# Adaptive-modulation sums moved from per-unit TensorE matmuls to VectorE block transpose and reduce, with two batched fold matmuls

A Trainium2 kernel in raw Bass, reviewed for correctness before it was run.

## The reference

~~~python
import math
import jax, jax.numpy as jnp
from jax import lax
import numpy as np
D_MODEL = 1024
BATCH = 1
SEQ = 512
DEPTH = 1
D_MIX = D_MODEL
D_POOL = D_MIX // 2
POOL_WINDOWS = (2, 4, 8, 16)
N_POOL_GROUPS = len(POOL_WINDOWS)
POOL_GROUP = D_POOL // N_POOL_GROUPS
D_GMLP = D_MIX - D_POOL
N_GMLP_HEADS = 8
GMLP_HEAD = D_GMLP // N_GMLP_HEADS
CHUNK = 128
D_FF = 2816
N_SUB = 3
N_MOD = 3
EPS = 1e-6
HALF_STEP = 0.5
kernel_name = "hybrid_pool_gmlp_macaron_adaln"
def rms_norm(x, g):
    xf = x.astype(jnp.float32)
    r = lax.rsqrt(jnp.mean(xf * xf, axis=-1, keepdims=True) + EPS)
    return (xf * r).astype(x.dtype) * g
def layer_norm(x, g, b):
    xf = x.astype(jnp.float32)
    mu = jnp.mean(xf, axis=-1, keepdims=True)
    var = jnp.mean(jnp.square(xf - mu), axis=-1, keepdims=True)
    return ((xf - mu) * lax.rsqrt(var + EPS)).astype(x.dtype) * g + b
def modulate(h, shift, scale):
    return h * (1.0 + scale[:, None, :]) + shift[:, None, :]
def swiglu(h, w_in, w_out):
    gu = h @ w_in
    g, u = jnp.split(gu, 2, axis=-1)
    return (jax.nn.silu(g) * u) @ w_out
def causal_multiscale_pool(xp, w_pool, pool_scale):
    B, S, _ = xp.shape
    xg = xp.reshape(B, S, N_POOL_GROUPS, POOL_GROUP)
    xf = xg.astype(jnp.float32)
    cs = jnp.cumsum(xf, axis=1)
    pos = jnp.arange(S, dtype=jnp.int32)
    outs = []
    for i, w in enumerate(POOL_WINDOWS):
        c_i = cs[:, :, i]
        c_prev = jnp.pad(c_i[:, :-w], ((0, 0), (w, 0), (0, 0)))
        cnt = jnp.minimum(pos + 1, w).astype(jnp.float32)[None, :, None]
        outs.append((c_i - c_prev) / cnt - xf[:, :, i])
    pooled = jnp.stack(outs, axis=2).astype(xp.dtype)
    mixed = jnp.einsum('bsgc,gcd->bsgd', pooled, w_pool)
    return mixed.reshape(B, S, D_POOL) * pool_scale
def chunked_spatial_gating(zb, ln_g, ln_b, w_spatial, b_spatial):
    B, S, _ = zb.shape
    z = jax.nn.gelu(zb)
    u, v = jnp.split(z, 2, axis=-1)
    v = layer_norm(v, ln_g, ln_b)
    vc = v.reshape(B, S // CHUNK, CHUNK, N_GMLP_HEADS, GMLP_HEAD)
    mask = jnp.tril(jnp.ones((CHUNK, CHUNK), dtype=bool))
    ws = jnp.where(mask[None], w_spatial, jnp.zeros((), w_spatial.dtype))
    sv = jnp.einsum('hts,bnshc->bnthc', ws, vc)
    sv = sv + jnp.transpose(b_spatial)[None, None, :, :, None]
    return u * sv.reshape(B, S, D_GMLP)
def setup_inputs(seed: int = 0) -> dict:
    key = jax.random.key(seed)
    ks = jax.random.split(key, 24)
    f32 = jnp.float32
    L, D = DEPTH, D_MODEL
    def nrm(k, shape, fan_in):
        return jax.random.normal(k, shape, f32) * (fan_in ** -0.5)
    def gain(k, shape):
        return 1.0 + 0.05 * jax.random.normal(k, shape, f32)
    return {
        "x": jax.random.normal(ks[0], (BATCH, SEQ, D), f32),
        "c": jax.random.normal(ks[1], (BATCH, D), f32),
        "w_ada": nrm(ks[2], (L, D, N_SUB * N_MOD * D), D),
        "b_ada": 0.02 * jax.random.normal(ks[3], (L, N_SUB * N_MOD * D), f32),
        "norm_ffn1_g": gain(ks[4], (L, D)),
        "ffn1_w_in": nrm(ks[5], (L, D, 2 * D_FF), D),
        "ffn1_w_out": nrm(ks[6], (L, D_FF, D), D_FF),
        "norm_mix_g": gain(ks[7], (L, D)),
        "w_mix_in": nrm(ks[8], (L, D, D_POOL + 2 * D_GMLP), D),
        "w_pool": nrm(ks[9], (L, N_POOL_GROUPS, POOL_GROUP, POOL_GROUP), POOL_GROUP),
        "pool_scale": gain(ks[10], (L, D_POOL)),
        "gmlp_ln_g": gain(ks[11], (L, D_GMLP)),
        "gmlp_ln_b": 0.02 * jax.random.normal(ks[12], (L, D_GMLP), f32),
        "w_spatial": nrm(ks[13], (L, N_GMLP_HEADS, CHUNK, CHUNK), CHUNK),
        "b_spatial": gain(ks[14], (L, N_GMLP_HEADS, CHUNK)),
        "w_mix_out": nrm(ks[15], (L, D_MIX, D), D_MIX),
        "norm_ffn2_g": gain(ks[16], (L, D)),
        "ffn2_w_in": nrm(ks[17], (L, D, 2 * D_FF), D),
        "ffn2_w_out": nrm(ks[18], (L, D_FF, D), D_FF),
        "norm_final_g": gain(ks[19], (D,)),
    }
def reference(x, c, w_ada, b_ada, norm_ffn1_g, ffn1_w_in, ffn1_w_out,
              norm_mix_g, w_mix_in, w_pool, pool_scale, gmlp_ln_g, gmlp_ln_b,
              w_spatial, b_spatial, w_mix_out, norm_ffn2_g, ffn2_w_in, ffn2_w_out,
              norm_final_g):
    B = x.shape[0]
    c_act = jax.nn.silu(c)
    for l in range(DEPTH):
        mod = (c_act @ w_ada[l] + b_ada[l]).reshape(B, N_SUB, N_MOD, D_MODEL)
        h = modulate(rms_norm(x, norm_ffn1_g[l]), mod[:, 0, 0], mod[:, 0, 1])
        x = x + HALF_STEP * mod[:, 0, 2][:, None, :] * swiglu(h, ffn1_w_in[l], ffn1_w_out[l])
        h = modulate(rms_norm(x, norm_mix_g[l]), mod[:, 1, 0], mod[:, 1, 1])
        proj = h @ w_mix_in[l]
        xa = proj[..., :D_POOL]
        zb = proj[..., D_POOL:]
        ya = causal_multiscale_pool(xa, w_pool[l], pool_scale[l])
        yb = chunked_spatial_gating(zb, gmlp_ln_g[l], gmlp_ln_b[l], w_spatial[l], b_spatial[l])
        mix = jnp.concatenate([ya, yb], axis=-1) @ w_mix_out[l]
        x = x + mod[:, 1, 2][:, None, :] * mix
        h = modulate(rms_norm(x, norm_ffn2_g[l]), mod[:, 2, 0], mod[:, 2, 1])
        x = x + HALF_STEP * mod[:, 2, 2][:, None, :] * swiglu(h, ffn2_w_in[l], ffn2_w_out[l])
    return rms_norm(x, norm_final_g)
_drawn_inputs = setup_inputs
def setup_inputs(seed=0):
    import zlib
    import numpy as np
    out = dict(_drawn_inputs(seed))
    spreads = {}
    factors = {'norm_ffn1_g': 2.728,
     'pool_scale': 2.871,
     'gmlp_ln_g': 4.97,
     'gmlp_ln_b': 27.477,
     'b_spatial': 3.495,
     'norm_ffn2_g': 3.579}
    for name, (base, spread) in spreads.items():
        noise = np.random.default_rng([zlib.crc32(name.encode()), seed]).standard_normal(out[name].shape)
        drawn = base * np.exp(spread * noise) if base else spread * noise
        out[name] = __import__('jax').numpy.asarray(drawn.astype(out[name].dtype))
    for name, factor in factors.items():
        out[name] = (out[name] * factor).astype(out[name].dtype)
    return out
~~~

## The kernel before

This version passed the check below.

Parts that the change does not touch are left out, as marked.

~~~python
from contextlib import ExitStack
import concourse.bass as bass
from concourse import mybir
P = 128
F32 = mybir.dt.float32
F32R = mybir.dt.float32r
ALU = mybir.AluOpType
ACT = mybir.ActivationFunctionType
EPS = 1e-6
HALF_STEP = 0.5
POOL_WINDOWS = (2, 4, 8, 16)
PAD = max(POOL_WINDOWS)
def build_program(nc, x, c, w_ada, b_ada, norm_ffn1_g, ffn1_w_in, ffn1_w_out, norm_mix_g, w_mix_in,
                  w_pool, pool_scale, gmlp_ln_g, gmlp_ln_b, w_spatial, b_spatial, w_mix_out,
                  norm_ffn2_g, ffn2_w_in, ffn2_w_out, norm_final_g, out):
    T, D = x.shape[1], x.shape[2]
    F = ffn1_w_out.shape[1]
    HEADS = w_spatial.shape[1]
    HC = D // 2 // HEADS
    KD, KF, KH = D // P, F // P, D // 2 // P
    NT = T // P
    NMOD = w_ada.shape[2] // P
    TILES = 2 * KD
    KC = KF // 2
    FULL, HALF = TILES * P, KC * P
    UP1 = 0
    DOWN1 = UP1 + KF
    MIXIN = DOWN1 + 2 * KD
    MIXOUT = MIXIN + 2 + KD // 2
    UP2 = MIXOUT + KD // 2
    DOWN2 = UP2 + KF
    END = DOWN2 + 2 * KD
    assert T == 512 and KF % 2 == 0 and D == 1024 and HEADS * HC == D // 2 and HC == 64
    FIRST = 2 * KD
    UNIT = 2 * P
    UNITS = (NMOD - FIRST) // 2
    assert KF < UNITS <= KF + KD and (UNITS - KF) % 2 == 0
    KA = KD // 2
    LAG = 2
    KV = 5
    rows, at = {}, 0
    for name, n in (("b_ada", NMOD), ("g1", KD), ("gmix", KD), ("g2", KD), ("gfin", KD),
                    ("pool_scale", KH), ("c", KD)):
        rows[name] = at
        at += n
    NV = at
    ctx = ExitStack()
    with ctx:
        def sb(name, shape, dt=F32, scope=ctx):
            return scope.enter_context(nc.sbuf_tensor(name, shape, dt))
        def sem(name):
            return ctx.enter_context(nc.semaphore(name))
        xT = sb("xT", [P, KD, T])
        w_raw = sb("w_raw", [P, 2, FULL])
        w_hi = sb("w_hi", [P, 2, FULL], F32R)
        w_lo = sb("w_lo", [P, 2, FULL], F32R)
        ada_raw = sb("ada_raw", [P, 2, KA, UNIT])
        ada_acc = sb("ada_acc", [P, 2, UNIT])
        work = sb("work", [P, 3, T])
        ident = sb("ident", [P, P])
        ones = sb("ones", [P, P])
        vcol = sb("vcol", [P, NV])
        c_act = sb("c_act", [P, KD])
        mod = sb("mod", [P, NMOD])
        gs = sb("gs", [P, 3, KD])
        half_gate = sb("half_gate", [P, 2, KD])
        small = sb("small", [P, 64])
        with ExitStack() as over_h:
            vrow = sb("vrow", [P, P], F32, over_h)
        with ExitStack() as over_h:
            out_tok = sb("out_tok", [P, NT, D], F32, over_h)
        h_hi = sb("h_hi", [P, KD, T], F32R)
        h_lo = sb("h_lo", [P, KD, T], F32R)
        with ExitStack() as over_a:
            ada_first = sb("ada_first", [P, KD, 2, KD, P], F32, over_a)
            acc_first = sb("acc_first", [P, KD, 2, P], F32, over_a)
# ... lines 77 to 93 left out
        ps = ctx.enter_context(nc.psum_tensor("ps", [P, 8, T], F32))
        SUM, MOD = 6, 7
        MOD_ODD = 5
# ... lines 97 to 195 left out
        def _(sp):
            def raw_free(chunk):
                if not (isinstance(chunk, int) and chunk < 2):
                    sp.wait_ge(lo_ready, chunk - 1)
            def load_pair(w, j, s, chunk):
                raw_free(chunk)
                for g in range(2):
                    sp.dma_start(pair_view(w_raw, s)[:, g], up_w(w)[:, :, g, bass.ds(j * P, P)])\
                      .then_inc(raw_full[s], 16)
            def load_two(w, col, s, chunk):
                raw_free(chunk)
                for g in range(2):
                    sp.dma_start(pair_view(w_raw, s)[:, g], kpn(w)[:, :, col + g * P:col + (g + 1) * P])\
                      .then_inc(raw_full[s], 16)
            def load_v(w, kq, s, chunk):
                raw_free(chunk)
                for g in range(2):
                    k0 = kq * 4 + 2 * g
                    sp.dma_start(v_view(w_raw, s)[:, 2 * g:2 * g + 2],
                                 kpn(w)[:, k0:k0 + 2, 2 * KH * P:3 * KH * P]).then_inc(raw_full[s], 16)
            def load_down(w, m, s, chunk):
                raw_free(chunk)
                for g, (k0, k1) in enumerate(((0, KC // 2), (KC // 2, KC))):
                    sp.dma_start(half_view(w_raw, s)[:, k0:k1], down_w(w)[:, s, k0:k1, bass.ds(m * P, P)])\
                      .then_inc(raw_full[s], 16)
            def load_ada(u):
                for s in range(2):
                    if not (isinstance(u, int) and u == 0):
                        sp.wait_ge(ada_link, u * KD - KA * (1 - s))
                    sp.dma_start(ada_raw[:, s], w_ada_v[:, s * KA:(s + 1) * KA,
                                                        bass.ds(u * UNIT + FIRST * P, UNIT)])\
                      .then_inc(ada_full[s], 16)
            def load_vec(name, v):
                n = v.shape[-1] // P
                sp.dma_start(vrow[rows[name]:rows[name] + n, :], v.rearrange("a (k p) -> (a k) p", p=P))\
                  .then_inc(vec_full, 16)
            def load_first(k):
                for sec in range(2):
                    sp.dma_start(ada_first[:, k, sec], w_ada_v[:, :, (sec * KD + k) * P:(sec * KD + k + 1) * P])\
                      .then_inc(first_full[k], 16)
            def load_x(t):
                sp.dma_start(x_tok[:, t, :], x[0, t * P:(t + 1) * P, :]).then_inc(x_full[t], 16)
            load_x(0)
            load_vec("c", c)
# ... lines 240 to 273 left out
            for q in range(2):
                load_two(w_mix_in, q * UNIT, q, MIXIN + 2 + q)
            sp.wait_ge(chunk_done, MIXIN)
            sp.dma_start(ws_raw[:], w_spatial[0].rearrange("h t s -> t h s")).then_inc(ws_full, 16)
            sp.dma_start(wp[:], w_pool[0].rearrange("g c d -> c g d")).then_inc(mix_full, 16)
            sp.dma_start(ln_g[:], gmlp_ln_g.to_broadcast([P, KH * P])).then_inc(mix_full, 16)
            sp.dma_start(ln_b[:], gmlp_ln_b.to_broadcast([P, KH * P])).then_inc(mix_full, 16)
            for h in range(HEADS):
                sp.dma_start(bias_t[(h % 2) * HC:(h % 2 + 1) * HC, h // 2, :],
# ... lines 283 to 293 left out
            for t in (0, 1, 2, 3):
                if t == 1:
                    sp.wait_ge(y_out_act, 1)
                else:
                    sp.wait_ge(y_out_dve, max(t, 1))
                sp.dma_start(out[0, t * P:(t + 1) * P, :], out_tok[:, t, :]).then_inc(out_full, 16)
            sp.wait_ge(out_full, 16 * NT)
        @block.gpsimd
        def _(pool):
            nc.gpsimd.memset(ident[:], 0.0).then_inc(consts, 1)
            pool.wait_ge(consts, 1)
            nc.gpsimd.affine_select(out=ident[:], in_=ident[:], compare_op=ALU.not_equal, fill=1.0,
                                    base=0, pattern=[[-1, P]], channel_multiplier=1).then_inc(consts, 1)
            nc.gpsimd.memset(minus_half, -0.5).then_inc(consts, 1)
            pool.wait_ge(chunk_done, MIXIN)
            nc.gpsimd.memset(xa[:, :, 0:PAD], 0.0).then_inc(pads, 1)
            nc.gpsimd.memset(window[:, :, 0:PAD], 0.0).then_inc(pads, 1)
            pool.wait_ge(ws_full, 16)
            nc.gpsimd.affine_select(out=ws_raw[:], in_=ws_raw[:], compare_op=ALU.is_ge, fill=0.0,
                                    base=0, pattern=[[0, HEADS], [-1, P]], channel_multiplier=1)\
                .then_inc(ws_masked, 1)
            pool.wait_ge(ln_stat, NT)
            nc.gpsimd.tensor_scalar(rstd_in, mv[:, :, 1], EPS, 0.0, ALU.add, ALU.add).then_inc(ln_eps, 1)
            pool.wait_ge(ln_eps, 1)
            pool.wait_ge(consts, 3)
            nc.gpsimd.tensor_tensor(rstd, rstd_in, minus_half, ALU.pow).then_inc(ln_rstd, 1)
            link = 0
# ... lines 321 to 341 left out
        def _(act):
# ... lines 343 to 353 left out
            def root(n):
                act.wait_ge(sum_done, n)
                nc.scalar.activation(r_tok, ps[:, SUM if n < 3 else MOD, 0:NT], ACT.Sqrt, bias=eps_col,
                                     scale=1.0 / D).then_inc(root_ready, 1)
            act.wait_ge(dve_const, 2)
            for t in range(NT):
                act.wait_ge(x_full[t], 16)
# ... lines 361 to 364 left out
            act.wait_ge(vcol_ready, 1)
            nc.scalar.activation(c_act[:], vcol[:, rows["c"]:rows["c"] + KD], ACT.Silu).then_inc(cact_ready, 1)
            act.wait_ge(x_sq, NT)
            nc.scalar.activation(r_tok, sum_tok, ACT.Sqrt, bias=eps_col, scale=1.0 / D).then_inc(root_ready, 1)
# ... lines 369 to 374 left out
            def up_step(j, jn, s, n_next, nxt):
# ... lines 376 to 380 left out
                act.wait_ge(prod_ready, jn + 1)
                nc.scalar.copy(a_hi[:, bass.ds(j, 1), :], work[:, 1:2, :]).then_inc(a_hi_ready, 1)
            def up(base, nth):
                for j in range(2):
                    up_step(j, j + nth * KF, j, FULL, (base + j + 2, base // 2 + 1))
# ... lines 386 to 389 left out
                for s in range(2):
                    j = KF - 2 + s
                    up_step(j, j + nth * KF, s, HALF, (base + j + 2, (base + j + 2) // 2))
            def square(m, x_count, added):
                act.wait_ge(x_new, x_count + 1)
                act.wait_ge(sq_added, added)
                src = xT[:, m, :] if isinstance(m, int) else xT[:, bass.ds(m, 1), :]
                dst = work[:, 0, :] if isinstance(m, int) else work[:, 0:1, :]
                nc.scalar.activation(dst, src, ACT.Square).then_inc(sq_ready, 1)
            def copy_out(m):
                act.wait_ge(out_T, m + 1)
                src = ps[:, SUM, :].rearrange("p (t f) -> p t f", t=NT)
                nc.scalar.copy(out_tok[:, :, bass.ds(m * P, P)], src).then_inc(out_copied, 1)
            def down(base, x_count, sq_count, last):
                nc.scalar.activation(dummy, ones[:, 0:1], ACT.Sqrt)
                with act.Fori(0, KD - 1) as m:
# ... lines 406 to 468 left out
        def _(dve):
# ... lines 470 to 482 left out
            def scale_block(n, count0, k):
                if k >= 2:
                    dve.wait_ge(h_ready, count0 + k - 1)
                nc.vector.scalar_tensor_tensor(work[:, k % 2, :], xT[:, k, :], gs[:, n, k:k + 1],
                                               ps[:, SUM, :], ALU.mult, ALU.mult).then_inc(scaled, 1)
            def lo_block(count0, shift_section, k):
                dve.wait_ge(h_hi_ready, count0 + k + 1)
                nc.vector.scalar_tensor_tensor(
                    h_lo[:, k, :], work[:, k % 2, :], mod_col(shift_section, k),
                    h_hi[:, k, :].bitcast(F32), ALU.add, ALU.subtract).then_inc(h_ready, 1)
            def norm(n, count0, shift_section):
                dve.wait_ge(r_spread, n + 1)
                for k in range(KD):
                    scale_block(n, count0, k)
                    if k >= 1:
                        lo_block(count0, shift_section, k - 1)
                lo_block(count0, shift_section, KD - 1)
            def gains(n, name, scale_section):
                nc.vector.scalar_tensor_tensor(
                    gs[:, n, :], mod[:, scale_section * KD:(scale_section + 1) * KD], 1.0,
                    vcol[:, rows[name]:rows[name] + KD], ALU.add, ALU.mult).then_inc(mod_ready, 1)
            def take_mod(c0, c1, n):
                nc.vector.tensor_tensor(mod[:, c0:c1], ps[:, MOD, c0:c1],
                                        vcol[:, rows["b_ada"] + c0:rows["b_ada"] + c1], ALU.add)\
                    .then_inc(mod_link, 1)
                dve.wait_ge(mod_link, n)
            def ada_unit(u, s_acc):
                if not (isinstance(u, int) and u < 2):
                    dve.wait_ge(ada_summed, u - 1)
                for k in range(KD):
                    if k % KA == 0:
                        dve.wait_ge(ada_full[k // KA], u * 16 + 16)
                    w = ada_raw[:, k // KA, k % KA, :]
                    if k == 0:
                        ins = nc.vector.tensor_scalar(ada_acc[:, s_acc, :], w, c_act[:, 0:1], None, ALU.mult)
                    else:
                        dve.wait_ge(ada_link, u * KD + k)
                        ins = nc.vector.scalar_tensor_tensor(ada_acc[:, s_acc, :], w, c_act[:, k:k + 1],
                                                             ada_acc[:, s_acc, :], ALU.mult, ALU.add)
                    ins.then_inc(ada_link, 1)
            def up_step(j, jn, s, base, n_next, ada):
                if ada:
                    ada_unit(j, s)
                dve.wait_ge(silu_ready, jn + 1)
                if not (isinstance(jn, int) and jn == 0):
                    dve.wait_ge(a_ready, jn)
                nc.vector.tensor_tensor(work[:, 1, :], work[:, 0, :], ps[:, 2 * s + 1, :], ALU.mult)\
                    .then_inc(prod_ready, 1)
                split_lo(s, n_next, j + (base + 2))
                dve.wait_ge(a_hi_ready, jn + 1)
                if isinstance(j, int):
                    dst, prod, hi = a_lo[:, j, :], work[:, 1, :], a_hi[:, j, :]
                else:
                    dst, prod, hi = a_lo[:, bass.ds(j, 1), :], work[:, 1:2, :], a_hi[:, bass.ds(j, 1), :]
                nc.vector.tensor_tensor(dst, prod, hi.bitcast(F32), ALU.subtract).then_inc(a_ready, 1)
            def up(base, nth, ada):
                if ada:
                    for s in range(2):
                        up_step(s, s, s, base, FULL, ada)
# ... lines 542 to 544 left out
                for s in range(2):
                    j = KF - 2 + s
                    up_step(j, j + nth * KF, s, base, HALF, ada)
            def update(m, n_mm, bank, gate, x_dst):
                dve.wait_ge(chunk_done, n_mm)
                nc.vector.scalar_tensor_tensor(x_dst, ps[:, bank:bank + 1, :], gate, x_dst,
                                               ALU.mult, ALU.add).then_inc(x_new, 1)
            def add_squares(sq_n):
                dve.wait_ge(sq_ready, sq_n)
                nc.vector.tensor_tensor(work[:, 1, :], work[:, 1, :], work[:, 0, :], ALU.add)\
                    .then_inc(sq_added, 1)
            def final_gain(m, x_count):
                dve.wait_ge(x_new, x_count + 1)
                if not (isinstance(m, int) and m == 0):
                    dve.wait_ge(out_T, m)
                if isinstance(m, int):
                    src, g = xT[:, m, :], vec("gfin", m)
                else:
                    src, g = xT[:, bass.ds(m, 1), :], vcol[:, bass.ds(m + rows["gfin"], 1)]
                dst = work[:, 2, :] if isinstance(m, int) else work[:, 2:3, :]
                nc.vector.tensor_scalar(dst, src, g, None, ALU.mult).then_inc(yg_scaled, 1)
            def down(base, x_count, sq_count, gate_n, ada, last):
                dve.wait_ge(a_ready, (gate_n + 1) * KF)
                nc.vector.memset(work[:, 1, :], 0.0).then_inc(sq_added, 1)
                def block_of(m, bank, unit):
                    if unit is not None:
                        ada_unit(*unit)
                    if isinstance(m, int):
                        gate, x_dst = half_gate[:, gate_n, m:m + 1], xT[:, m:m + 1, :]
                    else:
                        gate, x_dst = half_gate[:, gate_n, bass.ds(m, 1)], xT[:, bass.ds(m, 1), :]
                    if not (isinstance(m, int) and m == KD - 1):
                        for s in range(2):
                            split_lo(s, HALF, m * 2 + (base + 2 + s))
                    elif not last:
                        split_lo(0, FULL, base + 2 * KD)
                    update(m, m * 2 + (base + 2), bank, gate, x_dst)
                    if last:
                        final_gain(m, m + x_count)
                    if not (isinstance(m, int) and m == KD - 1):
                        add_squares(m + (sq_count + 1))
                pairs = (UNITS - KF) // 2 if ada else KD // 2 - 1
                if last:
                    for q in range(2):
                        block_of(q, 4 + q, None)
                with dve.Fori(1 if last else 0, pairs) as i:
                    for q in range(2):
                        block_of(i * 2 + q, 4 + q, (i * 2 + (q + KF), q) if ada else None)
                for m in range(2 * pairs, KD):
                    block_of(m, 4 + m % 2, None)
            nc.vector.memset(ones[:], 1.0).then_inc(dve_const, 1)
            nc.vector.memset(eps_col, EPS).then_inc(dve_const, 1)
            for t in range(PAD):
                nc.vector.memset(inv_count[:, t:t + 1], 1.0 / (t + 1)).then_inc(dve_const, 1)
            dve.wait_ge(dve_const, 2 + PAD)
            dve.wait_ge(vec_T, 1)
            nc.vector.tensor_copy(vcol[:], ps[:, SUM, 0:NV]).then_inc(vcol_ready, 1)
            for k in range(0, KD, 2):
                dve.wait_ge(x_T, k + 1)
                nc.vector.tensor_copy(xT[:, k, :], ps[:, k % 4, :]).then_inc(x_even, 1)
            dve.wait_ge(cact_ready, 1)
            def first_sum(k):
                dve.wait_ge(first_full[k], 32)
                for q in range(KV):
                    w, acc = ada_first[:, k, :, q, :], acc_first[:, k]
                    if q == 0:
                        ins = nc.vector.tensor_scalar(acc, w, c_act[:, 0:1], None, ALU.mult)
                    else:
                        dve.wait_ge(first_step, k * KV + q)
                        ins = nc.vector.scalar_tensor_tensor(acc, w, c_act[:, q:q + 1], acc,
                                                             ALU.mult, ALU.add)
                    ins.then_inc(first_step, 1)
            def first_block(k):
# ... lines 618 to 624 left out
                nc.vector.scalar_tensor_tensor(gs[:, 0, k:k + 1], mod_col(1, k), 1.0, vec("g1", k),
                                               ALU.add, ALU.mult).then_inc(first_gain, 1)
                dve.wait_ge(first_gain, k + 1)
                scale_block(0, 0, k)
            first_sum(0)
            dve.wait_ge(consts, 2)
            diagonal(0)
            split_lo(0, FULL, 0)
            first_sum(1)
            split_lo(1, FULL, 1)
            dve.wait_ge(r_spread, 1)
            dve.wait_ge(x_even, KD // 2)
            dve.wait_ge(x_odd, KD // 2)
            first_block(0)
            for k in range(2, KD):
                first_sum(k)
                first_block(k - 1)
                lo_block(0, 0, k - 2)
            first_block(KD - 1)
            lo_block(0, 0, KD - 2)
            lo_block(0, 0, KD - 1)
            up(UP1, 0, True)
            dve.wait_ge(ada_summed, KF - 1)
            take_mod(FIRST, FIRST + 2 * (KF - 1), 1)
            nc.vector.tensor_scalar(half_gate[:, 0, :], mod[:, 2 * KD:3 * KD], HALF_STEP, None, ALU.mult)\
                .then_inc(mod_ready, 1)
            dve.wait_ge(mod_ready, 1)
            down(DOWN1, 0, 0, 0, True, False)
            dve.wait_ge(ada_summed, UNITS)
            take_mod(FIRST + 2 * (KF - 1), NMOD, 2)
            gains(1, "gmix", 4)
            gains(2, "g2", 7)
            nc.vector.tensor_scalar(half_gate[:, 1, :], mod[:, 8 * KD:9 * KD], HALF_STEP, None, ALU.mult)\
                .then_inc(mod_ready, 1)
            dve.wait_ge(mod_ready, 4)
            diagonal(1)
            norm(1, KD, 3)
            split_lo(1, FULL, MIXIN + 1)
            for s in range(2):
                split_lo(s, FULL, MIXIN + 2 + s)
            for t in range(NT):
                dve.wait_ge(v_gelu, t + 1)
                nc.vector.bn_stats(stats[:, t, :], v_tok[:, t, :]).then_inc(ln_link, 1)
# ... lines 668 to 671 left out
            for t in range(NT):
                nc.vector.tensor_scalar(v_tok[:, t, :], v_tok[:, t, :], mv[:, t, 0:1], rstd[:, t:t + 1],
                                        ALU.subtract, ALU.mult).then_inc(ln_link, 1)
            dve.wait_ge(mix_full, 16 * (3 + HEADS))
            for t in range(NT):
                dve.wait_ge(ln_link, NT + t + 1)
                nc.vector.tensor_tensor(v_tok[:, t, :], v_tok[:, t, :], ln_g[:], ALU.mult).then_inc(ln_link, 1)
            for t in range(NT):
                dve.wait_ge(ln_link, 2 * NT + t + 1)
                nc.vector.tensor_tensor(v_tok[:, t, :], v_tok[:, t, :], ln_b[:], ALU.add).then_inc(vn_ready, 1)
            split_lo(0, FULL, MIXIN + 4)
            for g, w in enumerate(POOL_WINDOWS):
# ... lines 684 to 702 left out
            for g in range(KH):
# ... lines 704 to 707 left out
                b3 = bias_t[:, g:g + 1, :].to_broadcast([P, NT, P])
                nc.vector.tensor_tensor(v3, sv3, b3, ALU.add).then_inc(gate_link, 1)
                dve.wait_ge(gate_link, g + 1)
                nc.vector.tensor_tensor(pooled[:, g, :], pooled[:, g, :], u_gelu[:, g, :], ALU.mult)\
# ... lines 712 to 742 left out
        def _(pe):
            def product(dst, w_h, w_l, a_h, a_l, start, stop):
                nc.tensor.matmul(dst, w_h, a_h, start=start, stop=False)
                nc.tensor.matmul(dst, w_h, a_l, start=False, stop=False)
                return nc.tensor.matmul(dst, w_l, a_h, start=False, stop=stop)
            def pair(s, number, banks, src_hi, src_lo, wait_k=None):
                pe.wait_ge(lo_ready, number + 1)
                hi, lo = pair_view(w_hi, s), pair_view(w_lo, s)
                for k in range(KD):
                    if wait_k:
                        wait_k(k)
                    for g in range(2):
                        ins = product(ps[:, banks[g], :], hi[:, g, k, :], lo[:, g, k, :],
                                      src_hi[:, k, :], src_lo[:, k, :], k == 0, k == KD - 1)
                ins.then_inc(chunk_done, 1)
            def sum_unit(u, s):
                pe.wait_ge(ada_link, u * KD + KD)
                for t in range(2):
                    if isinstance(u, int):
                        col = FIRST + 2 * u + t
                        dst = ps[:, MOD, col:col + 1]
                    else:
                        dst = ps[:, MOD, bass.ds(u * 2 + (FIRST + t), 1)]
                    ins = nc.tensor.matmul(dst, ada_acc[:, s, t * P:(t + 1) * P], ones[:, 0:1],
                                           start=True, stop=True)
                ins.then_inc(ada_summed, 1)
            def up(base, nth):
                def h_block(k):
                    pe.wait_ge(h_ready, (2 * nth) * KD + k + 1)
                def step(j, s):
                    pe.wait_ge(prod_ready, j + (nth * KF - 1))
                    pair(s, j + base, (2 * s, 2 * s + 1), h_hi, h_lo, h_block if isinstance(j, int) and j == 0 else None)
                if nth == 0:
                    for j in (2, 3):
                        step(j, j - 2)
                        if j == 2:
                            sum_unit(0, 0)
                        sum_unit(j - 1, 3 - j)
                    with pe.Fori(2, KF // 2) as i:
                        for s in range(2):
                            step(i * 2 + s, s)
                            sum_unit(i * 2 + (s - 1), 1 - s)
                else:
                    for j in range(2):
                        step(j, j)
                    with pe.Fori(1, KF // 2) as i:
                        for s in range(2):
                            step(i * 2 + s, s)
            def down(base, gate_n, x_count, ada, last):
                def block_of(m, bank):
                    if not (isinstance(m, int) and m < 2):
                        pe.wait_ge(x_new, m + (x_count - 1))
                    for s in range(2):
                        pe.wait_ge(lo_ready, m * 2 + (base + s + 1))
                        pe.wait_ge(a_ready, gate_n * KF + (KC if s == 0 else KF))
                        hi, lo = half_view(w_hi, s), half_view(w_lo, s)
                        for k in range(KC):
                            ins = product(ps[:, bank, :], hi[:, k, :], lo[:, k, :],
                                          a_hi[:, s * KC + k, :], a_lo[:, s * KC + k, :],
                                          s == 0 and k == 0, s == 1 and k == KC - 1)
                        ins.then_inc(chunk_done, 1)
                        if last and s == 0 and not (isinstance(m, int) and m == 0):
                            transpose_out(m - 1)
                    if ada and isinstance(m, int) and m == 0:
                        pe.wait_ge(mod_ready, 1)
                    if ada and not (isinstance(m, int) and KF + m > UNITS):
                        sum_unit(m + (KF - 1), 1 - bank % 2)
                for m in range(2):
                    block_of(m, 4 + m)
                with pe.Fori(1, KD // 2 - 1) as i:
                    for q in range(2):
                        block_of(i * 2 + q, 4 + q)
                for m in range(KD - 2, KD):
                    block_of(m, 4 + m % 2)
            def transpose_out(m):
                pe.wait_ge(yg_scaled, m + 1)
                if not (isinstance(m, int) and m == 0):
                    pe.wait_ge(out_copied, m)
                for t in range(NT):
                    ins = nc.tensor.transpose(ps[:, SUM, t * P:(t + 1) * P], work[:, 2, t * P:(t + 1) * P],
                                              ident[:])
                ins.then_inc(out_T, 1)
            def sum_columns(bank, src, start, stop):
                for t in range(NT):
                    ins = nc.tensor.matmul(ps[:, bank, t:t + 1], work[:, src, t * P:(t + 1) * P],
                                           ones[:, 0:1], start=start and t == 0, stop=stop and t == NT - 1,
                                           skip_group_check=True)
                return ins
            def sum_squares(sq_n, bank):
                pe.wait_ge(sq_added, sq_n)
                sum_columns(bank, 1, True, False)
                pe.wait_ge(sq_ready, sq_n)
                sum_columns(bank, 0, False, True).then_inc(sum_done, 1)
            def spread(n):
                pe.wait_ge(diag_ready, n + 1)
                nc.tensor.matmul(ps[:, SUM, :], ones[:], work[:, 2, :], start=True, stop=True)\
                    .then_inc(r_spread, 1)
            pe.wait_ge(consts, 2)
            pe.wait_ge(vec_full, 16 * len(rows))
            nc.tensor.transpose(ps[:, SUM, 0:NV], vrow[0:NV, :], ident[0:NV, 0:NV]).then_inc(vec_T, 1)
            for t in range(NT):
                pe.wait_ge(x_full[t], 16)
            pe.wait_ge(vcol_ready, 1)
            pe.wait_ge(dve_const, 1)
            for k in range(KD):
                if k >= 4:
                    pe.wait_ge(x_odd if k % 2 else x_even, (k - 4) // 2 + 1)
                for t in range(NT):
                    ins = nc.tensor.transpose(ps[:, k % 4, t * P:(t + 1) * P],
# ... lines 852 to 856 left out
            for k in range(KD + LAG):
                if k < KD:
# ... lines 859 to 868 left out
                    for sec in range(2):
                        ins = nc.tensor.matmul(ps[:, bank, sec * KD + k:sec * KD + k + 1],
                                               acc_first[:, k, sec, :], ones[:, 0:1],
                                               start=False, stop=sec == 1, skip_group_check=True)
                    ins.then_inc(first_summed, 1)
                j = k - LAG
                if j >= 0:
                    pe.wait_ge(h_ready, j + 1)
                    for s in range(2):
                        pe.wait_ge(lo_ready, s + 1)
                        hi, lo = pair_view(w_hi, s), pair_view(w_lo, s)
                        for g in range(2):
                            ins = product(ps[:, 2 * s + g, :], hi[:, g, j, :], lo[:, g, j, :],
                                          h_hi[:, j, :], h_lo[:, j, :], j == 0, j == KD - 1)
                        if j == KD - 1:
                            ins.then_inc(chunk_done, 1)
            pe.wait_ge(first_gain, KD)
            up(UP1, 0)
            down(DOWN1, 0, 0, True, False)
            sum_squares(KD, SUM)
            spread(1)
            for s in range(2):
                pe.wait_ge(lo_ready, MIXIN + s + 1)
                hi, lo = v_view(w_hi, s), v_view(w_lo, s)
                for k in range(4):
                    pe.wait_ge(h_ready, KD + 4 * s + k + 1)
                    for t in range(NT):
                        ks, ts = 4 * s + k, slice(t * P, (t + 1) * P)
                        first, final = ks == 0, ks == KD - 1
                        nc.tensor.matmul(ps[:, t, :], h_hi[:, ks, ts], hi[:, k, :], start=first, stop=False)
                        nc.tensor.matmul(ps[:, t, :], h_hi[:, ks, ts], lo[:, k, :], start=False, stop=False)
                        ins = nc.tensor.matmul(ps[:, t, :], h_lo[:, ks, ts], hi[:, k, :], start=False,
                                               stop=final)
                ins.then_inc(chunk_done, 1)
# ... lines 903 to 915 left out
            for g in range(KH):
                pe.wait_ge(pooled_ready, g + 1)
                nc.tensor.matmul(ps[:, (6, 7, 0, 1)[g], :], wp[:, g, :], pooled[:, g, :], start=True,
                                 stop=True).then_inc(mixed, 1)
            pe.wait_ge(vn_ready, NT)
            for g in range(KH):
                pe.wait_ge(u_ready if g < 2 else y_ready, 2)
                for n in range(NT):
                    for i in range(2):
                        h = 2 * g + i
                        ins = nc.tensor.matmul(
                            ps[i * HC:(i + 1) * HC, (2, 3, 6, 7)[g], n * P:(n + 1) * P],
                            v_tok[:, n, h * HC:(h + 1) * HC], wsT[:, h, :], start=True, stop=True)
                ins.then_inc(spatial, 1)
            def y_block(k):
                pe.wait_ge(y_ready, k + 1)
            for q in range(KD // 2):
                if q == 0:
                    pe.wait_ge(y_ready, KH)
                elif q == 1:
                    pe.wait_ge(y32_ready, 2)
                else:
                    pe.wait_ge(x_new, KD + 2 * (q - 1))
                pair(q % 2, MIXOUT + q, (2 * (q % 2), 2 * (q % 2) + 1), y_hi, y_lo, y_block if q == 0 else None)
            sum_squares(2 * KD, SUM)
            spread(2)
            up(UP2, 1)
            down(DOWN2, 1, 2 * KD, False, True)
            transpose_out(KD - 1)
            sum_squares(3 * KD, MOD)
_INS = ["x", "c", "w_ada", "b_ada", "norm_ffn1_g", "ffn1_w_in", "ffn1_w_out", "norm_mix_g", "w_mix_in",
        "w_pool", "pool_scale", "gmlp_ln_g", "gmlp_ln_b", "w_spatial", "b_spatial", "w_mix_out",
        "norm_ffn2_g", "ffn2_w_in", "ffn2_w_out", "norm_final_g"]
def kernel(**inputs):
    import numpy as _np
    import concourse.bacc as _bacc
    from concourse import mybir as _mybir
    from concourse.bass_utils import run_bass_kernel_spmd as _run
    nc = _bacc.Bacc("TRN2", target_bir_lowering=False, num_devices=1)
    arrays, args = {}, []
    for name in _INS:
        a = _np.ascontiguousarray(inputs[name])
        arrays[f"in_{name}_dram"] = a
        args.append(nc.dram_tensor(f"in_{name}_dram", a.shape, _mybir.dt.from_np(a.dtype),
                                   kind="ExternalInput").ap())
    x = inputs["x"]
    args.append(nc.dram_tensor("out_dram", x.shape, _mybir.dt.from_np(_np.dtype(x.dtype)),
# ... lines 963 to 967 left out
~~~

## The change

The modulation vector is c_act times w_ada, accumulated per partition on VectorE and then summed across partitions. Instead of two one-column matmuls per unit between the FFN1 matmuls, VectorE transposes each 128x256 accumulator in 32x32 blocks and reduces each block into `ada_part`. TensorE then runs one matmul per batch against a 0/1 `fold` matrix, first for units 0 to 21 and then for units 22 to 27. `take_mod` picks the right column for each 32-partition quadrant, so the FFN1 loops on TensorE no longer carry the modulation work.

~~~diff
--- before.py
+++ after.py
@@ -34,8 +34,10 @@
     FIRST = 2 * KD
     UNIT = 2 * P
     UNITS = (NMOD - FIRST) // 2
     assert KF < UNITS <= KF + KD and (UNITS - KF) % 2 == 0
+    Q = 32
+    LINKS = KD + 2
     KA = KD // 2
     LAG = 2
     KV = 5
     rows, at = {}, 0
@@ -54,9 +56,12 @@
         w_raw = sb("w_raw", [P, 2, FULL])
         w_hi = sb("w_hi", [P, 2, FULL], F32R)
         w_lo = sb("w_lo", [P, 2, FULL], F32R)
         ada_raw = sb("ada_raw", [P, 2, KA, UNIT])
-        ada_acc = sb("ada_acc", [P, 2, UNIT])
+        ada_acc = sb("ada_acc", [P, UNIT])
+        ada_T = sb("ada_T", [P, UNIT])
+        ada_part = sb("ada_part", [P, UNITS, UNIT // Q])
+        fold = sb("fold", [P, P])
         work = sb("work", [P, 3, T])
         ident = sb("ident", [P, P])
         ones = sb("ones", [P, P])
         vcol = sb("vcol", [P, NV])
@@ -220,9 +225,9 @@
                       .then_inc(raw_full[s], 16)
             def load_ada(u):
                 for s in range(2):
                     if not (isinstance(u, int) and u == 0):
-                        sp.wait_ge(ada_link, u * KD - KA * (1 - s))
+                        sp.wait_ge(ada_link, u * LINKS - (LINKS - KA * (s + 1)))
                     sp.dma_start(ada_raw[:, s], w_ada_v[:, s * KA:(s + 1) * KA,
                                                         bass.ds(u * UNIT + FIRST * P, UNIT)])\
                       .then_inc(ada_full[s], 16)
             def load_vec(name, v):
@@ -500,30 +505,42 @@
             def gains(n, name, scale_section):
                 nc.vector.scalar_tensor_tensor(
                     gs[:, n, :], mod[:, scale_section * KD:(scale_section + 1) * KD], 1.0,
                     vcol[:, rows[name]:rows[name] + KD], ALU.add, ALU.mult).then_inc(mod_ready, 1)
-            def take_mod(c0, c1, n):
-                nc.vector.tensor_tensor(mod[:, c0:c1], ps[:, MOD, c0:c1],
-                                        vcol[:, rows["b_ada"] + c0:rows["b_ada"] + c1], ALU.add)\
-                    .then_inc(mod_link, 1)
-                dve.wait_ge(mod_link, n)
-            def ada_unit(u, s_acc):
-                if not (isinstance(u, int) and u < 2):
-                    dve.wait_ge(ada_summed, u - 1)
+            def take_mod(u0, u1, n):
+                dve.wait_ge(ada_summed, n)
+                c0, c1 = FIRST + 2 * u0, FIRST + 2 * u1
+                for b in range(P // Q):
+                    rows_b = slice(b * Q, (b + 1) * Q)
+                    sums = ps[rows_b, MOD, 0:(c1 - c0) * (P // Q)].rearrange("p (c b) -> p c b", b=P // Q)
+                    nc.vector.tensor_tensor(mod[rows_b, c0:c1], sums[:, :, b],
+                                            vcol[rows_b, rows["b_ada"] + c0:rows["b_ada"] + c1], ALU.add)\
+                        .then_inc(mod_link, 1)
+                dve.wait_ge(mod_link, n * (P // Q))
+            def ada_unit(u):
                 for k in range(KD):
+                    if not (isinstance(u, int) and u == 0 and k == 0):
+                        dve.wait_ge(ada_link, u * LINKS + k)
                     if k % KA == 0:
                         dve.wait_ge(ada_full[k // KA], u * 16 + 16)
                     w = ada_raw[:, k // KA, k % KA, :]
                     if k == 0:
-                        ins = nc.vector.tensor_scalar(ada_acc[:, s_acc, :], w, c_act[:, 0:1], None, ALU.mult)
+                        ins = nc.vector.tensor_scalar(ada_acc[:], w, c_act[:, 0:1], None, ALU.mult)
                     else:
-                        dve.wait_ge(ada_link, u * KD + k)
-                        ins = nc.vector.scalar_tensor_tensor(ada_acc[:, s_acc, :], w, c_act[:, k:k + 1],
-                                                             ada_acc[:, s_acc, :], ALU.mult, ALU.add)
+                        ins = nc.vector.scalar_tensor_tensor(ada_acc[:], w, c_act[:, k:k + 1],
+                                                             ada_acc[:], ALU.mult, ALU.add)
                     ins.then_inc(ada_link, 1)
+                dve.wait_ge(ada_link, u * LINKS + KD)
+                nc.vector.transpose(ada_T[:], ada_acc[:]).then_inc(ada_link, 1)
+                dve.wait_ge(ada_link, u * LINKS + (KD + 1))
+                dst = ada_part[:, u, :] if isinstance(u, int) else ada_part[:, bass.ds(u, 1), :]
+                src = ada_T[:].rearrange("p (b q) -> p b q", q=Q)
+                if not isinstance(u, int):
+                    dst = dst.rearrange("p a b -> p (a b)")
+                nc.vector.reduce_sum(dst, src, axis=mybir.AxisListType.X).then_inc(ada_link, 1)
             def up_step(j, jn, s, base, n_next, ada):
                 if ada:
-                    ada_unit(j, s)
+                    ada_unit(j)
                 dve.wait_ge(silu_ready, jn + 1)
                 if not (isinstance(jn, int) and jn == 0):
                     dve.wait_ge(a_ready, jn)
                 nc.vector.tensor_tensor(work[:, 1, :], work[:, 0, :], ps[:, 2 * s + 1, :], ALU.mult)\
@@ -567,9 +584,9 @@
                 dve.wait_ge(a_ready, (gate_n + 1) * KF)
                 nc.vector.memset(work[:, 1, :], 0.0).then_inc(sq_added, 1)
                 def block_of(m, bank, unit):
                     if unit is not None:
-                        ada_unit(*unit)
+                        ada_unit(unit)
                     if isinstance(m, int):
                         gate, x_dst = half_gate[:, gate_n, m:m + 1], xT[:, m:m + 1, :]
                     else:
                         gate, x_dst = half_gate[:, gate_n, bass.ds(m, 1)], xT[:, bass.ds(m, 1), :]
@@ -588,16 +605,22 @@
                     for q in range(2):
                         block_of(q, 4 + q, None)
                 with dve.Fori(1 if last else 0, pairs) as i:
                     for q in range(2):
-                        block_of(i * 2 + q, 4 + q, (i * 2 + (q + KF), q) if ada else None)
+                        block_of(i * 2 + q, 4 + q, i * 2 + (q + KF) if ada else None)
                 for m in range(2 * pairs, KD):
                     block_of(m, 4 + m % 2, None)
             nc.vector.memset(ones[:], 1.0).then_inc(dve_const, 1)
             nc.vector.memset(eps_col, EPS).then_inc(dve_const, 1)
             for t in range(PAD):
                 nc.vector.memset(inv_count[:, t:t + 1], 1.0 / (t + 1)).then_inc(dve_const, 1)
             dve.wait_ge(dve_const, 2 + PAD)
+            dve.wait_ge(consts, 2)
+            nc.vector.reduce_sum(fold[:, 0:Q], ident[:].rearrange("p (b q) -> p q b", q=Q),
+                                 axis=mybir.AxisListType.X).then_inc(dve_const, 1)
+            dve.wait_ge(dve_const, 3 + PAD)
+            for b in range(1, P // Q):
+                nc.vector.tensor_copy(fold[:, b * Q:(b + 1) * Q], fold[:, 0:Q]).then_inc(dve_const, 1)
             dve.wait_ge(vec_T, 1)
             nc.vector.tensor_copy(vcol[:], ps[:, SUM, 0:NV]).then_inc(vcol_ready, 1)
             for k in range(0, KD, 2):
                 dve.wait_ge(x_T, k + 1)
@@ -643,17 +666,15 @@
             first_block(KD - 1)
             lo_block(0, 0, KD - 2)
             lo_block(0, 0, KD - 1)
             up(UP1, 0, True)
-            dve.wait_ge(ada_summed, KF - 1)
-            take_mod(FIRST, FIRST + 2 * (KF - 1), 1)
+            take_mod(0, KF, 1)
+            gains(1, "gmix", 4)
             nc.vector.tensor_scalar(half_gate[:, 0, :], mod[:, 2 * KD:3 * KD], HALF_STEP, None, ALU.mult)\
                 .then_inc(mod_ready, 1)
-            dve.wait_ge(mod_ready, 1)
+            dve.wait_ge(mod_ready, 2)
             down(DOWN1, 0, 0, 0, True, False)
-            dve.wait_ge(ada_summed, UNITS)
-            take_mod(FIRST + 2 * (KF - 1), NMOD, 2)
-            gains(1, "gmix", 4)
+            take_mod(KF, UNITS, 2)
             gains(2, "g2", 7)
             nc.vector.tensor_scalar(half_gate[:, 1, :], mod[:, 8 * KD:9 * KD], HALF_STEP, None, ALU.mult)\
                 .then_inc(mod_ready, 1)
             dve.wait_ge(mod_ready, 4)
@@ -754,42 +775,31 @@
                     for g in range(2):
                         ins = product(ps[:, banks[g], :], hi[:, g, k, :], lo[:, g, k, :],
                                       src_hi[:, k, :], src_lo[:, k, :], k == 0, k == KD - 1)
                 ins.then_inc(chunk_done, 1)
-            def sum_unit(u, s):
-                pe.wait_ge(ada_link, u * KD + KD)
-                for t in range(2):
-                    if isinstance(u, int):
-                        col = FIRST + 2 * u + t
-                        dst = ps[:, MOD, col:col + 1]
-                    else:
-                        dst = ps[:, MOD, bass.ds(u * 2 + (FIRST + t), 1)]
-                    ins = nc.tensor.matmul(dst, ada_acc[:, s, t * P:(t + 1) * P], ones[:, 0:1],
-                                           start=True, stop=True)
-                ins.then_inc(ada_summed, 1)
+            def sum_units(u0, u1):
+                pe.wait_ge(ada_link, u1 * LINKS)
+                pe.wait_ge(dve_const, 2 + PAD + P // Q)
+                nc.tensor.matmul(ps[:, MOD, 0:(u1 - u0) * UNIT // Q], fold[:],
+                                 ada_part[:, u0:u1, :].rearrange("p u b -> p (u b)"), start=True, stop=True)\
+                    .then_inc(ada_summed, 1)
             def up(base, nth):
                 def h_block(k):
                     pe.wait_ge(h_ready, (2 * nth) * KD + k + 1)
                 def step(j, s):
                     pe.wait_ge(prod_ready, j + (nth * KF - 1))
                     pair(s, j + base, (2 * s, 2 * s + 1), h_hi, h_lo, h_block if isinstance(j, int) and j == 0 else None)
                 if nth == 0:
-                    for j in (2, 3):
-                        step(j, j - 2)
-                        if j == 2:
-                            sum_unit(0, 0)
-                        sum_unit(j - 1, 3 - j)
-                    with pe.Fori(2, KF // 2) as i:
+                    with pe.Fori(1, KF // 2) as i:
                         for s in range(2):
                             step(i * 2 + s, s)
-                            sum_unit(i * 2 + (s - 1), 1 - s)
                 else:
                     for j in range(2):
                         step(j, j)
                     with pe.Fori(1, KF // 2) as i:
                         for s in range(2):
                             step(i * 2 + s, s)
-            def down(base, gate_n, x_count, ada, last):
+            def down(base, gate_n, x_count, last):
                 def block_of(m, bank):
                     if not (isinstance(m, int) and m < 2):
                         pe.wait_ge(x_new, m + (x_count - 1))
                     for s in range(2):
@@ -802,12 +812,8 @@
                                           s == 0 and k == 0, s == 1 and k == KC - 1)
                         ins.then_inc(chunk_done, 1)
                         if last and s == 0 and not (isinstance(m, int) and m == 0):
                             transpose_out(m - 1)
-                    if ada and isinstance(m, int) and m == 0:
-                        pe.wait_ge(mod_ready, 1)
-                    if ada and not (isinstance(m, int) and KF + m > UNITS):
-                        sum_unit(m + (KF - 1), 1 - bank % 2)
                 for m in range(2):
                     block_of(m, 4 + m)
                 with pe.Fori(1, KD // 2 - 1) as i:
                     for q in range(2):
@@ -883,9 +889,12 @@
                         if j == KD - 1:
                             ins.then_inc(chunk_done, 1)
             pe.wait_ge(first_gain, KD)
             up(UP1, 0)
-            down(DOWN1, 0, 0, True, False)
+            sum_units(0, KF)
+            down(DOWN1, 0, 0, False)
+            pe.wait_ge(mod_ready, 2)
+            sum_units(KF, UNITS)
             sum_squares(KD, SUM)
             spread(1)
             for s in range(2):
                 pe.wait_ge(lo_ready, MIXIN + s + 1)
@@ -939,9 +948,9 @@
                 pair(q % 2, MIXOUT + q, (2 * (q % 2), 2 * (q % 2) + 1), y_hi, y_lo, y_block if q == 0 else None)
             sum_squares(2 * KD, SUM)
             spread(2)
             up(UP2, 1)
-            down(DOWN2, 1, 2 * KD, False, True)
+            down(DOWN2, 1, 2 * KD, True)
             transpose_out(KD - 1)
             sum_squares(3 * KD, MOD)
 _INS = ["x", "c", "w_ada", "b_ada", "norm_ffn1_g", "ffn1_w_in", "ffn1_w_out", "norm_mix_g", "w_mix_in",
         "w_pool", "pool_scale", "gmlp_ln_g", "gmlp_ln_b", "w_spatial", "b_spatial", "w_mix_out",
~~~

## The check

The check is the build for the chip, then a run in the instruction-level simulator with its race detector on. The run must end, and the outputs must be finite and agree with the reference within bounds. The ways it can end:

A. it passes
B. a data race: two accesses to the same memory (SBUF, PSUM or DRAM) that nothing orders, a PSUM bank conflict among them
C. a semaphore race: a wait that different increments can meet, or an increment or clear that is not ordered with a wait and can change what the wait sees
D. deadlock or hang: instructions wait on each other for ever, whether the build finds the cycle, the simulator stops, or the run times out
E. NaN or inf turns up in an output or on the way
F. wrong values: finite, but they differ from the reference by more than the check allows
G. a read of memory that was never written or still holds another tile's data, or an access out of bounds
H. the build refuses the kernel: no space, an operand or instruction that the hardware rules do not allow, or a check of the builder such as low-precision accumulation
I. the chip stops the program with an error

## The review, before the run

Constants: KD=8, KF=22, NMOD=72, FIRST=16, UNIT=256, UNITS=28, LINKS=10, KA=4, PAD=16.

**Layout, the riskiest part.**
- By the Trainium skill's VectorE page, the engine's transpose works on independent 32x32 blocks. Hence `ada_T[32a+i, 32b+j] = ada_acc[32a+j, 32b+i]`.
- Reducing over j gives `ada_part[32a+i, u, b]`, the sum over quadrant a for column 32b+i.
- `fold` is the ident columns summed over four blocks and copied three times, so fold[p,m]=1 when p%32 equals m%32.
- The matmul gives out[m, 8u+b], the full sum for column 32b+(m%32).
- Column t*128+32b'+i of unit u lies at 8u+4t+b'. `take_mod` reads `sums[:, :, b]` at 4c+b with c=2u+t, on rows 32b to 32b+31. The two match.
- Operand starts are 0, 32, 64 and 96, with 32 partitions each. The two inputs are one PSUM and one SBUF operand in the same quadrant.

**ada_link.**
- Each unit adds 8 products, one transpose and one reduce, which is 10.
- The self-waits are 10u+k, 10u+8 and 10u+9. The next unit's k=0 waits for 10(u+1), so the single `ada_acc` and `ada_T` are free before they are rewritten.
- In `load_ada`, `u * LINKS - (LINKS - KA * (s + 1))` is 10(u-1)+4 for s=0 and 10(u-1)+8 for s=1. Those are exactly the last reads of each raw half.
- `sum_units` waits for 220 and 280. VectorE runs 22 units in `up` and 6 in `down` (pairs=3, u=22..27). Only VectorE increments this semaphore.

**fold and dve_const.** The increments are 2+16+1+3=22, and PE waits for `2 + PAD + P // Q`=22. The copies wait for 19 before reading the first block. `ident` is guarded by `dve.wait_ge(consts, 2)`; GpSimd reaches that without waiting on VectorE, so there is no cycle.

**PSUM bank 7.**
- The first matmul writes columns 0:176, inside 512. It overwrites the early sums in columns 0:16, which VectorE has consumed before `first_gain` reaches KD, and PE waits for that before `up`.
- The second matmul writes columns 0:48 after `pe.wait_ge(mod_ready, 2)`. VectorE can raise mod_ready only after `mod_link` reaches 4, so all four quadrant reads are done.
- While VectorE reads bank 7, PE uses banks 4 and 5 in `down`, then bank 6 in `sum_squares`. The mix phase returns to bank 7 only after `spread(1)`, which waits for a diagonal issued after the second `take_mod`.

**mod_ready.** The order is now gains(1), half_gate 0, gains(2), half_gate 1. The waits at 2 and 4 count them correctly. The first batch fills mod 16:60, which covers sections 2 and 4. Section 7 (56:64) and section 8 (64:72) are used only after the second batch.

**Deadlock.** VectorE blocks on `ada_summed` 1 only after every `up_step`, so PE has already finished its up chunks and its 220 is met. VectorE blocks on 2 after `down`; by then PE has every down input, mod_ready is 2 and ada_link is 280.

**PE loops.** `pe.Fori(1, KF // 2)` covers j=2..21. Removing `sum_unit` loses no needed order: `prod_ready` still frees the up banks and `x_new` frees banks 4 and 5.

**Initialisation.** `ada_part` is written 8 wide for every unit read, and all of `fold` and `ada_T` is written.

**Space.** The net addition is 1408 bytes per partition. The visible tensors plus two 44 KiB activation tiles come to about 208,400 bytes, against about 212,800 usable. The hidden overlay could reduce the margin.

**Numerics.** All sums are fp32 with exact 0/1 weights; only the summation order changes.

**Least trusted place.** This is the fp32 `nc.vector.transpose` over [128,256], together with the `reduce_sum` into a register-offset slice that is rearranged after `bass.ds`. Neither form appears in the visible earlier code. The skill supports the multi-block transpose, and merging a size-1 dimension leaves a plain 8-element row.

Chances: A 0.88, B 0.02, C 0.01, D 0.01, E 0.005, F 0.025, G 0.01, H 0.035, I 0.005.

Forecast: A

## The result

The version passed the check.

## Which parts matter

Each of these was run through the same check:

- the change without its part at lines 224 to 525 (from `sp.wait_ge(ada_link, u * KD - KA * (1 - s))`) of the kernel before: was refused by the build ("IndexError: too many indices for AP: access pattern is 2-dimensional, but 3 were indexed /   line 657, in _: up(UP1, 0, True) /   line 546, in up: up_step(s, s, s, base, FULL, ada)")

## Why

The version passed, so the orders and indices below hold in the simulator. The reasons are read from the printed code, because no run isolates them one by one.

**Column layout.** The transpose works in 32x32 blocks, so after `reduce_sum` row 32a+i, block b of `ada_part` holds quadrant a's share of unit column 32b+i. `fold` has a one wherever p and m agree modulo 32. The matmul therefore adds the four shares and repeats the sums in every quadrant. `sums[:, :, b]`, taken on `rows_b` only, puts each block's sum back on its own rows. Taking one b for all 128 rows would give rows of the other quadrants the wrong block, finite but wrong (not run).

**`ada_link`.** A unit now adds ten: eight products, one transpose, one reduce. The load wait becomes 10(u-1)+4 and 10(u-1)+8, the last reads of the two halves of `ada_raw`. With the old expression `u * KD - KA * (1 - s)`, unit 2's first half would wait only for 12. Unit 1 still has two products to read from that half, so the DMA could overwrite it (not run).

**One accumulator instead of two.** TensorE no longer reads `ada_acc`; only VectorE does. `dve.wait_ge(ada_link, u * LINKS + k)` at k=0 waits for the whole previous unit. The waits for 10u+8 and 10u+9 place each result before its reader on the same engine.

**Bank 7.** The first batch overwrites columns 0 to 175 after `pe.wait_ge(first_gain, KD)`. `take_mod` waits for `ada_summed`, then for all four quadrant reads through `mod_link`. The second batch waits for `mod_ready` 2, which follows those reads. Its wait for `ada_link` 280 implies the same, since VectorE issues units 22 to 27 after the first `take_mod`. The explicit `mod_ready` wait thus looks redundant; its removal was not run.

**`fold` and the moved gain.** `dve_const` reaches 18 + 1 + 3 = 22, the value TensorE waits for. The first batch fills `mod` columns 16 to 59, which covers section 4 (32 to 39), so `gains(1, "gmix", 4)` may move up. `gains(2, "g2", 7)` needs columns 56 to 63 and stays after the second batch. Moving it up too would read columns 60 to 63 before they are written (not run).

**What the part left out shows.** Without the part at lines 224 to 525, the build stops with "IndexError: too many indices for AP: access pattern is 2-dimensional, but 3 were indexed". This fits the old `ada_acc[:, s_acc, :]` meeting the new two-dimensional `ada_acc`. It suggests that the new shape and the new `ada_unit` belong together. The build stopped before anything was run, so it says nothing about whether the waits, the fold or the column selection are right.

Not settled: which single waits are necessary, anything in the lines left out, and whether the change saves time.

## On a chip

The Trainium skill's VectorE page describes the engine's transpose as independent 32x32 blocks but times it only for bf16, so the fp32 `nc.vector.transpose` on [128, 256] remains to be tried on a chip. No chip run or timing is shown, so the same holds for the register-offset `reduce_sum` and for any speed gain.

## The review in hindsight

The forecast was right. Two steps decided it. The first was the index derivation from `ada_acc` through the blockwise transpose, `fold` and `sums[:, :, b]`. The second was the recount of `ada_link` at ten per unit against every wait on three engines.

The review placed least trust in the fp32 transpose and the rearranged register-offset destination. The build and the simulator accepted both. Its space estimate left a small margin and noted that the hidden overlay could reduce it; the build found room.

One point can be added on bank 7. The review rests the protection of the second matmul on `pe.wait_ge(mod_ready, 2)`, and that argument holds as written. The wait for `ada_link` 280 already implies that the first `take_mod` has finished, because VectorE issues units 22 to 27 after it. 

## What to carry to other kernels

When an accumulator changes shape, change every user with it; here the build refused the version whose VectorE users were left old. When the number of increments per unit changes, recompute every wait on that semaphore on every engine, DMA loads included. When a VectorE transpose stands in for a cross-partition step, write the index map for its 32x32 blocks and follow one element to its final row and column.
